# A change to a kernel

A Trainium2 kernel in raw Bass. Each change is traced through the code before it is run; then its result is given, and at the end why.

## The inputs

From the reference program:

~~~python
D_MODEL = 1024
BATCH = 1
SEQ = 512
DEPTH = 1
DEC_BATCH = 8
DEC_SEQ = 8
PAST_LEN = 4096
PAGE_SIZE = 128
N_META = 16
D_LRU = 1024
LRU_BLOCKS = 16
LRU_BW = D_LRU // LRU_BLOCKS
LRU_CONV = 4
LRU_C = 8.0
ML_HEADS = 4
D_ML = 1024
ML_DH = D_ML // ML_HEADS
MLSTM_CHUNK = 64
D_FF = 2816
FFN_CONV = 3
N_IN = D_LRU + 4 * D_ML + 2 * ML_HEADS + 2 * D_MODEL
EPS = 1e-6
kernel_name = "hawk_mlstm_parallel_gated_convffn_step"
~~~

The reference program's inputs, by name, type and shape:

~~~text
x_prompt: float32 [1, 512, 1024]
x_sample: float32 [8, 8, 1024]
state_lru_conv: float32 [1, 8, 3, 1024]
state_lru_h: float32 [1, 8, 1024]
state_mlstm_C: float32 [1, 8, 4, 256, 256]
state_mlstm_n: float32 [1, 8, 4, 256]
state_mlstm_m: float32 [1, 8, 4]
state_ffn_conv: float32 [1, 8, 2, 5632]
meta_tokens: float32 [16, 1024]
norm1_g: float32 [1, 1024]
w_in: float32 [1, 1024, 7176]
b_in: float32 [1, 7176]
lru_conv_w: float32 [1, 4, 1024]
lru_conv_b: float32 [1, 1024]
lru_w_r: float32 [1, 16, 64, 64]
lru_b_r: float32 [1, 1024]
lru_w_i: float32 [1, 16, 64, 64]
lru_b_i: float32 [1, 1024]
lru_lambda: float32 [1, 1024]
mlstm_head_g: float32 [1, 1024]
w_branch_a: float32 [1, 1024, 1024]
w_branch_b: float32 [1, 1024, 1024]
w_out: float32 [1, 1024, 1024]
norm2_g: float32 [1, 1024]
w_up: float32 [1, 1024, 5632]
ffn_conv_w: float32 [1, 3, 5632]
ffn_conv_b: float32 [1, 5632]
w_down: float32 [1, 2816, 1024]
final_g: float32 [1024]
~~~

## The kernel

This version passes the check below. Parts that the changes do not touch are left out, as marked.

~~~python
import numpy as np
import concourse.bass as bass
from concourse import mybir
from contextlib import ExitStack
F32 = mybir.dt.float32
F32R = mybir.dt.float32r
ALU = mybir.AluOpType
ACT = mybir.ActivationFunctionType
AX = mybir.AxisListType
ds = bass.ds
D = 1024
P = 128
KT = D // P
SEQ, META = 512, 16
TP = SEQ + META
NB, LS = 8, 8
T = TP + NB * LS
# ... lines 18 to 22 left out
TT = -(-T // P)
LAST = T - (TT - 1) * P
TAIL = LAST - NB * LS
NS = NB + 1
HEADS, DH = 4, 256
# ... lines 28 to 82 left out
LRU_TURN = (4, 6, 9, 11, 13, 15, 17, 19)
LRU_EXP = (5, 7, 10, 12, 14, 16, 18, 20)
LRU_ROOT = (6, 8, 12, 14, 16, 18, 21, 21)
LRU_SPLIT = (7, 9, 13, 15, 17, 19, 22, 23)
LRU_SWAP = (0, 6, 7, 9, 12, 14, 16, 18)
U0 = LW - 1
US = U0 + TP
UGR = LW - 1 + LS
UW = US + UGR * NB
UN = UW - (LW - 1)
UH = UN // 2
def proj_slot(h, n):
    return TILES["proj", h, n] % 2 if h else (T_HEAD0 + n) % 2
def main_tile(g):
    if g < 16:
        return T_U + g
    return TILES["proj", 0, g - 16] if g < 24 else T_WA + g - 24
TW = TT * P
# ... lines 101 to 115 stand in the diff
def z_of_keys(kappa):
    h, j = divmod(kappa, NKW)
    return NZ * h + (j + 1 if j < TT else TT + 4 * (j - TT + 1))
T_WB = T_NEXT
T_OUT = T_WB + 8
T_FFN = T_OUT + 8
T_FIN = T_FFN + 2 * B_HALF
FC_SET = P // 18
FC = -(-UPT // FC_SET)
TB = 4 * T
SLOT = 4 * HK * P
WS = P + 16
LINE = 256
SHIFT = 192
UP0 = FW - 1
US0 = UP0 + SEQ
UG = FW - 1 + LS
UW_F = US0 + UG * NS
CV_N = SEQ + UG * NB
# ... lines 135 to 148 left out
class Chain:
# ... lines 150 to 157 left out
    def link(self, ins):
        self(ins)
        self.wait()
    def loop(self, first, last, per, body):
        start = self.n
        with self.eng.Fori(first, last) as i:
# ... lines 164 to 166 left out
            assert self.n == per, (self.n, per)
# ... lines 168 to 174 left out
N0 = TP + PAIR
def flat(ap):
    return ap.rearrange("p o t -> p (o t)")
def hybrid_layer(nc, a, o):
    w_in, b_in = a["w_in"][0], a["b_in"][0]
    ctx = ExitStack()
    with ctx:
        base = 16512
        def sb(name, shape, off, dt=F32):
            return nc.alloc_sbuf_tensor_at(name, shape, dt, offset=base + off)
# ... lines 185 to 187 left out
        o_c = o_a + 16 * TB + LINE
        o_b = o_c + 8 * TB
        o_h = o_b + 8 * TB
        o_p = o_h + 85568
        SB_HEAD = 6 * TB + 10272 + 640
# ... lines 193 to 209 left out
        assert 4 * D * (TT - 1) <= 7 * TB
        x_tok = sb("x_tok", [P, TT, D], o_h)
        SB = SB_HEAD
# ... lines 213 to 215 left out
        assert 4 * D * TT + 128 * KT + 256 + 4 * P <= SB
        rrow = sb("rms_row", [P, T], o_h + 8 * TB)
# ... lines 218 to 220 left out
        k = head_slot("k", [P, 2, TW], 2 * TB)
        so = head_slot("sig_o", [P, 2, T], 2 * TB + 8 * TW)
        kt = head_slot("k_tok", [P, TT, DH], 4 * TB + 8 * TW)
        vt = head_slot("v_tok", [P, TT, VE], 4 * TB + 8 * TW + 5120)
        vl = [sb(f"v_lo{s}", [P, TT, VE], o_h + SB * s + 4 * TB + 8 * TW + 5120, F32R) for s in range(2)]
        assert 4 * TB + 8 * TW + 5120 + 4 * TT * VE <= SB
# ... lines 227 to 235 left out
        th = [sb("lru_tanh0", [P, UN], o_b + 6 * TB), sb("lru_tanh1", [P, UN], r + 40 * UN)]
        us = [sb("uc_swapped0", [P, UN], o_h + 2 * TB + 8 * TW), sb("uc_swapped1", [P, UN], o_h)]
# ... lines 238 to 241 left out
        qe = sb("q_e", [P, 2, T], r)
        cs = sb("c_sample", [P, 4, 2, DH], r + 2 * TB)
        cp0 = sb("c_prompt0", [P, 2, VE], r + 2 * TB + 8192)
        e1 = r + 2 * TB + 10272
        wt1 = sb("w_t1", [P, TW], e1 + TB)
        nt = sb("num_tok", [P, TT, VW], e1 + TB + 4 * TW)
        assert 2 * TB + 10272 + TB + 4 * TW + 4 * TT * VW <= 25152
        qz = sb("q_padded", [P, 2, NB, 32], r + 25152)
        vf = sb("v_feat", [P, 2, TW], r + 27200)
        ebcs = [sb("e_int0", [P, T], r + 32320), sb("e_int1", [P, T], e1)]
        assert 32320 + TB + 2 * SB <= 85568
        late = sb("c_late", [P, 2, 2, DH], o_h + 8 * TB)
        def state(h, idx):
            if idx < 4:
                return cs[:, idx]
            if idx < 6 and h + 1 == HEADS:
                return late[:, idx - 4]
            spare = hb[:, idx + 2] if idx < 6 else vf[:, idx - 6]
            return spare[:, 0:2 * DH].rearrange("p (i v) -> p i v", v=DH)
        end = [SLOT * n + 4 * (D if n < 2 else KT * WS) for n in range(6)]
        qn = sb("q_n", [P, 2, P], end[0])
        pt = sb("p_t", [P, P], end[1])
        nsq = sb("num_sq", [P, DH], end[1] + 512)
        kw = [sb(f"k_w{s}", [P, DH], end[2 + s]) for s in range(3)]
        kh = [sb(f"k_hi{s}", [P, DH], end[2 + s], F32R) for s in range(3)]
        pl = sb("p_lo", [P, P], end[1], F32R)
# ... lines 268 to 279 stand in the diff
        mh = shifted("mh", o_h + SB + LINE - 96)
        ml = shifted("ml", o_h + SB + LINE - 96 + 8 * TB)
        xsq = sb("x_sq", [P, 2, T], o_c)
        rbc = sb("rstd", [P, T], o_c + 2 * TB)
        fout = sb("f_out", [18 * FC_SET, FC, P], o_c + 3 * TB)
        gh = sb("gh", [P, HK, TD], o_h, F32R)
        gl = sb("gl", [P, HK, TD], o_h + HK * TB, F32R)
        r = o_h + 2 * HK * TB
        up = sb("up", [P, 2, UW_F], r)
        cv = sb("conv", [P, 2, CV_N + 4], r + 8 * UW_F)
        r += 8 * UW_F + 8 * (CV_N + 4)
        flast = sb("f_last", [P, UPT, 18], r)
        pr = sb("product", [P, TD], o_c + 3 * TB + 8 * D)
        whi3 = sb("whi_third", [P, HK * P], o_p - 2 * SLOT - 64, F32R)
        wlo3 = sb("wlo_third", [P, HK * P], o_p - SLOT - 64, F32R)
        assert r + 72 * UPT <= o_p - 2 * SLOT - 64
        gate_in_w = stage[:, 0, D + 296:D + 296 + 8 * KT].rearrange("p (k c) -> p k c", c=8)
        gate_z = sb("gate_z", [P, T], o_b + 7 * TB)
# ... lines 298 to 315 left out
        assert 16 * FIN + 4 * D * TT + 12 * TD <= 16 * TB + LINE
# ... lines 317 to 328 left out
        cp = [cp0, sb("c_prompt1", [P, 2, VE], r + 1312)]
# ... lines 330 to 345 left out
        hdram = nc.dram_tensor("head_rows", [DH, TW], F32, kind="Internal").ap()
        kdram, vdram = (nc.dram_tensor(n_, [TW, DH], F32, kind="Internal").ap() for n_ in ("key_rows", "value_rows"))
        mdram = nc.dram_tensor("merged_rows", [P, SPILL[2] - SPILL[0], T - M0], F32, kind="Internal").ap()
# ... lines 349 to 351 left out
        bank = ctx.enter_context(nc.psum_tensor("bank", [P, 4, 512], F32))
# ... lines 353 to 355 left out
        def Y(n):
            return bank[:, n % 2, 0:VE]
        def NU(n):
            return bank[:, n % 2, 400:432]
        ZP = bank[:, 2:4, 0:VE]
# ... lines 361 to 363 left out
        def of(z, t0=0, t1=T):
            return z[:, BEGIN + t0:BEGIN + t1]
        def of_down(z, t0, t1=T):
            return z[:, 512 - HALF_D + t0:512 - HALF_D + t1]
        def of_first(z, t0=0, t1=T):
# ... lines 369 to 417 left out
        scores, p_done = sem("scores"), sem("p_done")
# ... lines 419 to 421 left out
        qe_done, kw_done, y_done, y_evicted, z_done, z_evicted = (
            sem("qe_done"), sem("kw_done"), sem("y_done"), sem("y_evicted"), sem("z_done"),
            sem("z_evicted"))
# ... lines 425 to 427 left out
        head_hi, head_lo = sem("head_hi"), sem("head_lo")
# ... lines 429 to 459 left out
        def _(sp):
# ... lines 461 to 475 left out
            def load_tile(dst, sems, i):
# ... lines 477 to 479 left out
                elif i < TT - 1:
                    sp.dma_start(dst[:, i], xp[P * i - META:P * i - META + P]).then_inc(sems[i], 16)
                else:
                    sp.dma_start(dst[0:TAIL, i], xp[SEQ - TAIL:SEQ]).then_inc(sems[i], 16)
                    sp.dma_start(dst[TAIL:LAST, i], xs).then_inc(sems[i], 16)
            for i in range(2):
                load_tile(x_tok, x_in, i)
            load(1, 1, w_in, slice(0, P))
            load_tile(x_tok, x_in, 2)
            load(2, 0, w_in, slice(P, 2 * P))
# ... lines 490 to 497 left out
            for hf in range(2):
                lo_, hi_ = slice(BW * hf, BW * hf + BW), slice(BW - BW * hf, 2 * BW - BW * hf)
# ... lines 500 to 504 left out
            load(3, 1, w_in, slice(2 * P, 3 * P))
# ... lines 506 to 516 left out
            load(4, 0, w_in, slice(3 * P, 4 * P))
# ... lines 518 to 520 left out
            with nc.allow_non_contiguous_dma(reason="32 single values"):
                sp.dma_start(mst, a["state_mlstm_m"][0].rearrange("b h -> h b")).then_inc(gate_rows_in, 16)
            sp.wait_ge(w_lo, 3)
            load(5, 1, w_in, slice(4 * P, 5 * P))
# ... lines 525 to 528 left out
            def head_col(n):
                h, part, j = n // 8, PARTS[n % 8 // 2], n % 2
                return D * (1 + part) + DH * h + P * j
            def main_load(g):
                b = B_U + g
                sp.wait_ge(w_lo, b - 1)
                if g < 16:
                    c0 = P * g if g < 8 else COL_GA + P * (g - 8)
                    load(b, b % 2, w_in, slice(c0, c0 + P))
                elif g < 24:
                    c0 = head_col(g - 16)
                    load(b, b % 2, w_in, slice(c0, c0 + P))
                else:
                    load(b, b % 2, a["w_branch_a"][0], slice(P * (g - 24), P * (g - 24) + P))
# ... lines 543 to 572 left out
            load_tokens(0, vt[0][:, :, 0:DH], vdram, v_stored, vt_in[0])
# ... lines 574 to 578 left out
            def head_load(n):
# ... lines 580 to 585 left out
                load(b, b % 2, w_in, slice(c0, c0 + P))
            def c_load(h, idx):
                if h:
                    sp.wait_ge(c_out[idx], 16 * h)
                if h + 1 == HEADS and idx in (4, 5):
                    sp.wait_ge(z_evicted, NZ * (HEADS - 1))
                if h + 1 < HEADS and idx >= 6:
                    sp.wait_ge(kv_turned, 4 * (h + 2))
                sp.dma_start(state(h, idx), a["state_mlstm_C"][0, ORDER[idx], h].rearrange("(i p) v -> p i v", p=P)
                             ).then_inc(c_in[idx], 16)
            def c_store(h, idx):
                sp.wait_ge(z_evicted, NZ * h + TT + idx + 1)
                sp.dma_start(o["s_mlstm_C"][0, ORDER[idx], h].rearrange("(i p) v -> p i v", p=P), state(h, idx)
                             ).then_inc(c_out[idx], 16)
            def spread_load(h):
                s = h % 2
                if h >= 2:
                    sp.wait_ge(z_evicted, NZ * (h - 1))
# ... lines 604 to 611 left out
            def spill(f0, f1):
                sp.wait_ge(tile_evicted, T_WA + f1)
                sp.dma_start(mdram[:, f0 - SPILL[0]:f1 - SPILL[0]], merged[:, f0:f1, M0:]
                             ).then_inc(x_spill, 16)
            head_load(8)
            spill(SPILL[0], SPILL[1])
            head_load(9)
            spill(SPILL[1], SPILL[2])
# ... lines 620 to 624 left out
            with nc.allow_non_contiguous_dma(reason="32 single values"):
# ... lines 626 to 629 left out
            def next_load(h, j):
                if h + 1 < HEADS:
                    head_load(8 * (h + 2) + j)
                else:
                    sp.wait_ge(w_lo, B_WB + j - 1)
                    load(B_WB + j, (B_WB + j) % 2, wb, slice(P * j, P * j + P))
# ... lines 636 to 648 left out
            for h in range(HEADS):
                for n in range(2 if h else 3, 8):
                    if h and n == 3:
                        store_heads(h - 1)
                    elif h and n == 4:
# ... lines 654 to 669 left out
                sp.wait_ge(z_evicted, NZ * h + TT)
                sp.dma_start(o["p_mlstm_C"][0, 0, h].rearrange("(i p) v -> p i v", p=P), cp[h % 2][:, :, 0:DH]
                             ).then_inc(cp_out, 16)
                if h + 1 == HEADS:
                    sp.wait_ge(x_spill, 48)
                    sp.dma_start(merged[:, SPILL[0]:SPILL[2], M0:], mdram).then_inc(x_spill, 16)
# ... lines 676 to 678 left out
                if h + 1 < HEADS:
                    load_tokens(h + 1, vt[(h + 1) % 2][:, :, 0:DH], vdram, v_stored, vt_in[(h + 1) % 2])
# ... lines 681 to 689 left out
            for j in (2, 3):
                sp.wait_ge(w_lo, B_WB + j - 1)
                load(B_WB + j, (B_WB + j) % 2, wb, slice(P * j, P * j + P))
# ... lines 693 to 700 left out
            for i in range(2, 4):
                for j in range(2):
                    b = B_WB + 2 * i + j
                    sp.wait_ge(w_lo, b - 1)
                    load(b, (B_WB + j) % 2, wb, slice(256 * i + 128 * j, 256 * i + 128 * j + P))
# ... lines 706 to 775 left out
        def _(pool):
# ... lines 777 to 804 left out
            def lo(b, slot, n):
                pool.wait_ge(w_hi, b)
                pool.tensor_tensor(spaced(wlo[:, slot]), packed(stage[:, slot, 0:n]), spaced(whi[:, slot]).bitcast(F32),
                                   ALU.subtract).then_inc(w_lo, 1)
# ... lines 809 to 816 left out
            pool.tensor_tensor(spaced(wlo3), packed(stage[:, 1, 0:D]), spaced(whi3).bitcast(F32), ALU.subtract
# ... lines 818 to 832 left out
            for s in range(2):
                st(pool.memset(vl[s][:, 0:4, DH:VE].bitcast(F32), 0.0))
                st(pool.memset(vt[s][:, 4, DH:VE], 1.0))
# ... lines 836 to 842 left out
            for i in range(2 * B_HALF):
# ... lines 844 to 846 left out
                if i % B_HALF < 2 * HK:
                    pool.tensor_tensor(spaced(l_), packed(stage[:, b % 2, 0:D]), spaced(w_).bitcast(F32), ALU.subtract
                                       ).then_inc(w_lo, 1)
                else:
                    pool.tensor_tensor(l_, stage[:, b % 2, :], w_.bitcast(F32), ALU.subtract).then_inc(w_lo, 1)
        @block.scalar
        def _(act):
            st = Chain(act, act_step)
            def hi(b, slot, n, t, loaded):
# ... lines 856 to 858 left out
                act.activation(spaced(whi[:, slot]), packed(stage[:, slot, 0:n]), ACT.Copy).then_inc(w_hi, 1)
# ... lines 860 to 879 left out
            def square_tile(i):
                n = P if i < TT - 1 else LAST
# ... lines 882 to 886 left out
            def rms_of(i):
                n = P if i < TT - 1 else LAST
# ... lines 889 to 892 left out
            def scale_tile(i):
                n = P if i < TT - 1 else LAST
                act.wait_ge(rinv_done, i + 1)
                act.activation(x_scaled[i][0:n, :], x_tok[0:n, i], ACT.Copy, scale=rinv[0:n, i:i + 1]).then_inc(xs_act, 1)
            def xn_high(n):
                f, t0, t1 = job(n)
                act.wait_ge(tile_done, T_XN + (n + 1 if n >= 8 else n // 2 * 2 + 2))
                act.activation(xh[:, f, t0:t1], turned(n), ACT.Copy, scale=cols[:, C_N1 + f:C_N1 + f + 1]
                               ).then_inc(xn_hi, 1)
            def x_copy(n):
# ... lines 903 to 905 left out
                act.activation(x_raw[:, f, t0:t1], turned(n), ACT.Copy).then_inc(tile_evicted, 1)
            def columns(t, m0, m1):
                act.wait_ge(tile_done, t + 1)
                for m in range(m0, m1):
                    c0 = 0 if m else C_N2
                    ins = act.activation(cols[:, P * m + c0:P * m + ROWS[m]],
                                         wide[t % 2][:, P * (m - m0) + c0:P * (m - m0) + ROWS[m]], ACT.Copy)
# ... lines 913 to 919 left out
            act.activation(cols[:, C_N1:C_N1 + 8], ring_bank(3)[:, 0:8], ACT.Copy).then_inc(tile_evicted, 1)
# ... lines 921 to 939 left out
            act.activation(spaced(whi3), packed(stage[:, 1, 0:D]), ACT.Copy).then_inc(w_hi, 1)
# ... lines 941 to 949 left out
            act.activation(rms_rows[:, :], bank[0:TT, 0, 0:P], ACT.Copy).then_inc(rms_copied, 1)
# ... lines 951 to 973 left out
            def lru_split(p):
                act.wait_ge(lru_h, p + 1)
                st(act.activation(hh[:, p, 0:TP], uc[:, p, 0:TP], ACT.Copy))
                act.activation(hh[:, p, TP:T].rearrange("p (b l) -> p b l", l=LS),
                               uc_samples(p), ACT.Copy
# ... lines 979 to 995 left out
            def evict_u(g):
# ... lines 997 to 1000 left out
                st(act.activation(u[:, g, U0:US], of(z, 0, TP), ACT.Identity, bias=bias))
                act.wait_ge(tile_evicted, t)
                act.activation(u[:, g, US:UW].rearrange("p (b l) -> p b l", l=UGR)[:, :, LW - 1:],
                               of(z, TP).rearrange("p (b l) -> p b l", l=LS), ACT.Identity, bias=bias
# ... lines 1005 to 1011 left out
            def project(n):
# ... lines 1013 to 1015 left out
                if h == HEADS:
                    jj = n - 8 * HEADS
                    if jj == 0:
                        act.wait_ge(z_evicted, NZ * (HEADS - 1))
                    elif jj == 4:
# ... lines 1021 to 1034 left out
                elif part == 0:
# ... lines 1036 to 1047 left out
            def gate_evict():
# ... lines 1049 to 1051 left out
                act.activation(by_halves(gs[:, 1, :]), bank[32:32 + HEADS, 2:4, 0:T // 2], ACT.Copy
# ... lines 1053 to 1060 left out
            act.activation(by_halves(gate_z[:, :]), bank[:, 2:4, 0:T // 2], ACT.Copy).then_inc(gate_copied, 1)
            for g in range(RAW, 31):
# ... lines 1063 to 1070 left out
                elif g < 16:
# ... lines 1072 to 1075 left out
                elif g < 24:
                    project(g - 16)
                elif g == 24:
                    act.wait_ge(lc_done, 1)
                    st(act.activation(conv_out[:, :], bank2(0)[0:27, :], ACT.Copy))
                    act.activation(h_out[:, :], bank2(1)[0:72, 0:P], ACT.Copy).then_inc(lc_ready, 1)
            act.wait_ge(gt_done, 1)
            act.activation(guard, bank[:, 3, 0:4 * TT], ACT.Exp, scale=-1.0).then_inc(guard_ready, 1)
            spread(0)
            def squares(h, c):
                n = TT * h + c
                act.wait_ge(y_evicted, n + 1)
                if n:
                    act.wait_ge(sq_done, n)
                if h and c == 0:
                    act.wait_ge(var_done, h)
                act.activation(nsq[:, :], nt[:, c, 0:DH], ACT.Square, accum_out=nss[:, c:c + 1]).then_inc(sq_done, 1)
            def hb_split(f):
                act.activation(xh[:, f, M0:], hb[:, f, M0:], ACT.Copy).then_inc(hb_hi, 1)
            def norm_root(h):
                act.wait_ge(var_done, h + 1)
                act.activation(rtok, rtok, ACT.Sqrt).then_inc(root_done, 1)
            def value_hi(h):
                if h == 0:
                    act.wait_ge(x_spill, 48)
# ... lines 1101 to 1113 stand in the diff
            value_hi(0)
            for h in range(HEADS):
# ... lines 1116 to 1122 stand in the diff
                    project_hi(8 * (h + 1) + n)
                    if n == 7 and h + 1 < HEADS:
                        value_hi(h + 1)
                    if n == 5 and h + 1 < HEADS:
                        spread(h + 1)
                    if 1 <= n <= TT:
                        squares(h, n - 1)
                    if n == 6:
                        norm_root(h)
                    if n == 7 and h + 1 == HEADS:
                        for f in range(6):
                            act.wait_ge(x_free, f // 2 + 1)
                            act.wait_ge(head_done, f + 1)
                            hb_split(f)
                    project(8 * (h + 1) + n)
            act.wait_ge(tile_done, T_WB)
            for f in (6, 7):
                act.wait_ge(head_done, 2 * (HEADS - 1) + f - 5)
                hb_split(f)
            hi(B_WB + 1, (B_WB + 1) % 2, D, T_WB, loads_of(B_WB + 1))
            def wb_pair(i):
                for j in range(2):
# ... lines 1145 to 1149 left out
                    act.activation(flat(mh[:, ds(f, 1), M0:]), flat(merged[:, ds(f, 1), M0:]), ACT.Copy).then_inc(m_hi, 1)
            wb_pair(0)
            act.wait_ge(n_turned, 1)
            act.activation(n_rows[:, :], by[0:72, 0:P], ACT.Copy).then_inc(n_ready, 1)
# ... lines 1154 to 1156 left out
            def ffn_hi(i):
# ... lines 1158 to 1161 left out
                if i % B_HALF < 2 * HK:
                    act.activation(spaced(ffn_weight(i)[0]), packed(stage[:, b % 2, 0:D]), ACT.Copy).then_inc(w_hi, 1)
                else:
                    act.activation(ffn_weight(i)[0], stage[:, b % 2, :], ACT.Copy).then_inc(w_hi, 1)
            def out_pair(i, final=False):
                for j in range(2):
# ... lines 1168 to 1176 left out
                    act.activation(flat(xh[:, ds(f, 1), M0:]), flat(resid[:, ds(f, 1), M0:]), ACT.Copy,
# ... lines 1178 to 1187 left out
            for h in range(2):
# ... lines 1189 to 1192 left out
                def product_hi(k_):
                    act.wait_ge(prod_done, HK * h + k_ + 1)
                    act.activation(gh[:, k_], pr[:, :], ACT.Copy).then_inc(g_hi, 1)
# ... lines 1196 to 1209 left out
                else:
                    def square(m):
# ... lines 1212 to 1217 left out
                        act.activation(resid[:, m, META:], resid[:, m, META:], ACT.Copy,
# ... lines 1219 to 1227 left out
                    st(act.activation(flat(fout[:, 0:full]), bank2(0)[0:18 * FC_SET, 0:P * full], ACT.Copy))
                    st.wait()
                    act.activation(fout[0:rest, full], bank2(0)[0:rest, P * full:P * full + P], ACT.Copy
# ... lines 1231 to 1238 left out
            def part_square(m, part):
# ... lines 1240 to 1243 left out
                if m == 6:
                    act.wait_ge(fin_sq, 7 + 2 * part)
                    act.activation(resid[:, 6, t0:t1], resid[:, 6, t0:t1], ACT.Copy, scale=cols[:, C_FG + 6:C_FG + 7]
# ... lines 1247 to 1251 left out
            def scaled_rows(part):
                act.wait_ge(fin_rms, part + 1)
                for j, i in enumerate(final_tiles[part]):
                    n = P if i < TT - 1 else TD - SEQ
                    act.wait_ge(fin_turned, part * (TT - LATE) + j + 1)
                    act.activation(y[0:n, i, 6 * P:D], final(i)[0:n], ACT.Copy, scale=rmsf[0:n, i:i + 1]).then_inc(y_act, 1)
# ... lines 1258 to 1266 left out
        def _(dve):
# ... lines 1268 to 1271 left out
            def square_tile(i, count):
                n = P if i < TT - 1 else LAST
# ... lines 1274 to 1279 left out
            def invert(i):
                n = P if i < TT - 1 else LAST
                dve.wait_ge(rms_done, i + 1)
                dve.reciprocal(rinv[0:n, i:i + 1], rms[0:n, i:i + 1]).then_inc(rinv_done, 1)
            def scale_tile(i, c0, c1):
                n = P if i < TT - 1 else LAST
# ... lines 1286 to 1289 left out
            def xn_low(n):
                f, t0, t1 = job(n)
                dve.wait_ge(xn_hi, n + 1 if n >= 8 else n // 2 * 2 + 2)
                mul_add(xl[:, f, t0:t1], turned(n), cols[:, C_N1 + f:C_N1 + f + 1], xh[:, f, t0:t1].bitcast(F32),
                        ALU.mult, ALU.subtract).then_inc(xn_lo, 1)
# ... lines 1295 to 1369 left out
            sam = slice(TP, T)
# ... lines 1371 to 1383 left out
            def lru_scan(p):
# ... lines 1385 to 1393 left out
                st(cpy(hlast[:, :, p], x[:, TP - 1:UN:UGR]))
            def lru_lo(p):
# ... lines 1396 to 1398 left out
                st(tt(hl[:, p, 0:TP], x[:, 0:TP], hh[:, p, 0:TP].bitcast(F32), ALU.subtract))
                st.wait()
                st.link(tt(rest.rearrange("p (b l) -> p b l", l=LS),
                           uc_samples(p), hh[:, p, TP:T].bitcast(F32).rearrange("p (b l) -> p b l", l=LS),
                           ALU.subtract))
                cpy(hl[:, p, TP:T], rest).then_inc(lru_lo_, 1)
# ... lines 1405 to 1412 left out
            def gates_log():
                log1p_rest(yy, s3, s4, s5, LSE_MID)
                st.link(ts(yy, f_, 0.0, None, ALU.min))
                st.link(tt(f_, yy, s3, ALU.subtract))
# ... lines 1417 to 1428 left out
            def gates_rows():
                A, M, Bc = yy, s4, s3
                st(dve.memset(gq[0:96 + HEADS, TP + PAIR:TW], 0.0))
                st.link(tt(A, Bc, M, ALU.subtract))
# ... lines 1433 to 1435 left out
                st(tt(gq[32:32 + HEADS, 0:N0], ig[:, 0:N0], Bc[:, 0:N0], ALU.subtract))
                st(tt(late_pairs(gq[32:32 + HEADS, N0:TW]), grouped(ig[:, N0:T], PAIR), grouped(Bc[:, N0:T], PAIR),
                      ALU.subtract))
                st(cpy(gq[96:96 + HEADS, 0:N0], M[:, 0:N0]))
                st(cpy(late_pairs(gq[96:96 + HEADS, N0:TW]), grouped(M[:, N0:T], PAIR)))
            def gates_inter():
                A, M = yy, s4
                st(cpy(gq[64:64 + HEADS, 0:P], A[:, 0:P]))
                for c in range(1, TT):
                    e = P * c + (P if c < 4 else TAIL)
                    st(ts(gq[64:64 + HEADS, P * c:e], A[:, P * c:e], M[:, P * c - 1:P * c], None, ALU.add))
# ... lines 1447 to 1449 left out
                st(cpy(mout, M[:, TP - 1:T:LS]))
# ... lines 1451 to 1468 left out
            for g in range(3, 24):
# ... lines 1470 to 1482 left out
                elif g == 20:
                    gates_log_first()
                elif g == 22:
                    log1p_terms(s4, s5, LSE_TERMS - 1, LSE_MID)
                elif g == 23:
# ... lines 1488 to 1523 left out
            def hb_rest(f):
                dve.wait_ge(hb_hi, f + 1)
                tt(xl[:, f, M0:], hb[:, f, M0:], xh[:, f, M0:].bitcast(F32), ALU.subtract).then_inc(hb_lo, 1)
            def turn_blocks(h, src, n):
                dve.wait_ge(tile_evicted, TILES["proj", h, n] + 1)
                if n == 3:
                    dve.wait_ge(k_stored, 16 * 8 * (h + 1))
                elif h > 1:
                    dve.wait_ge(ht_stored, 16 * 8 * (h - 1))
                for j in range(2):
                    dve.transpose(turn_tmp[j], src[:, j, :]).then_inc(kv_turned, 1)
            def gated_head(h):
                dve.wait_ge(ht_in, 48 * (h + 1))
                for f in (2 * h, 2 * h + 1):
                    mul_add(hb[:, f, M0:], hb[:, f, M0:], cols[:, C_HG + f:C_HG + f + 1], so[h % 2][:, f % 2, M0:],
                            ALU.mult, ALU.mult).then_inc(head_done, 1)
            for h in range(HEADS):
                s = h % 2
                ebc, cpr = ebcs[s], cp[s]
                def queries():
                    dve.wait_ge(tile_evicted, TILES["proj", h, 5] + 1)
# ... lines 1545 to 1551 stand in the diff
                    if h == 0:
                        st.wait()
                    for p in range(2):
                        at = PAIR + LS * p
                        tt(qz[:, :, p:NB:2, at:at + LS],
                           q[s][:, :, TP:T].rearrange("p i (j l) -> p i j l", l=PAIR)[:, :, :, LS * p:LS * p + LS],
                           ebc[:, TP:T].rearrange("p (i j l) -> p i j l", i=1, l=PAIR)[:, :, :, LS * p:LS * p + LS]
                           .to_broadcast([P, 2, NB // 2, LS]), ALU.mult).then_inc(qe_done, 1)
                    dve.wait_ge(qe_done, 6 * h + 4)
                    for p in range(2):
                        at = PAIR + LS * p
                        tt(qn[:, :, :].rearrange("p i (j l) -> p i j l", l=2 * PAIR)[:, :, :, at:at + LS],
                           qz[:, :, p:NB:2, at:at + LS],
                           nst[:, 1 + p:NS:2, 2 * h:2 * h + 2].rearrange("p j (i o) -> p i j o", o=1)
                           .to_broadcast([P, 2, NB // 2, LS]), ALU.mult).then_inc(qe_done, 1)
# ... lines 1567 to 1578 stand in the diff
                    tt(cl[:, :, :], cpr[:, :, :], ch[:, :, :].bitcast(F32), ALU.subtract).then_inc(head_lo, 1)
                for c in range(TT):
                    n, kap = TT * h + c, NZ * h + c
                    w = wt[s][:, P * c:P * c + P]
                    dve.wait_ge(scores, n + 1)
                    dve.wait_ge(w_done, n + 1)
# ... lines 1585 to 1597 stand in the diff
                        dve.wait_ge(kw_done, kappa + 1)
                        mul_add(kl[:, :], kt[s][:, c], wcol, kh[kappa % 3][:, :].bitcast(F32), ALU.mult, ALU.subtract
                                ).then_inc(head_lo, 1)
                    def prob_low():
                        dve.wait_ge(head_hi, his(h, "probs", c))
                        tt(pl[:, :], pt[:, :], ph[:, :].bitcast(F32), ALU.subtract).then_inc(head_lo, 1)
                    def update_prompt():
                        dve.wait_ge(z_done, kap + 1)
                        last_ = P * c + (P if c < 4 else TAIL) - 1
                        if c == 0:
                            if h >= 2:
                                dve.wait_ge(cp_out, 16 * (h - 1))
                            cpy(cpr[:, :, :], ZP).then_inc(z_evicted, 1)
                            return
                        dve.wait_ge(z_evicted, kap)
                        mul_add(cpr[:, :, :], cpr[:, :, :], ebc[:, last_:last_ + 1], ZP).then_inc(z_evicted, 1)
                    def update_sample(idx):
                        dve.wait_ge(z_done, kap + idx + 2)
                        C, col = state(h, idx).rearrange("p i v -> p (i v)"), TP + LS * ORDER[idx] + LS - 1
                        mul_add(C, C, ebc[:, col:col + 1], bank[:, idx % 4]).then_inc(z_evicted, 1)
                    def y_evict():
                        dve.wait_ge(y_done, n + 1)
                        cpy(nt[:, c, :], Y(n)[:, 0:VW]).then_inc(y_evicted, 1)
                    if c == 0:
                        dve.wait_ge(kt_in[s], moved(h))
                    if c < 4:
                        if c == 0:
                            value_low()
                        prob_low()
                        keys(c, w[:, P - 1:P])
                        if c == 0:
                            queries()
                        else:
                            query_low(c)
                        if c == 1:
                            sample_queries()
                        elif c == 2 and h + 1 < HEADS:
                            mask_add(h + 1)
                        elif c == 3:
                            if h + 1 < HEADS:
                                turn_blocks(h + 1, k[(h + 1) % 2], 1)
                            if h:
                                gated_head(h - 1)
# ... lines 1641 to 1647 stand in the diff
                        at = PAIR + LS * p + LS - 1
                        st.link(dve.tensor_reduce(wsum[:, p:p + 1], w[:, at:P:2 * PAIR], axis=AX.X, op=ALU.add))
                        keys(TT + p, wsum[:, p:p + 1])
                    update_prompt()
                    nall = nst[:, 1:NS, 2 * h:2 * h + 2]
                    dec = ebc[:, TP + LS - 1:T:LS].rearrange("p (b o) -> p b o", o=1)
                    st.link(tt(ntmp, nall, dec.to_broadcast([P, NB, 2]), ALU.mult))
                    dve.wait_ge(y_done, n + 1)
                    st(tt(nall.rearrange("p (j b) i -> p j b i", b=2), ntmp.rearrange("p (j b) i -> p j b i", b=2),
                          NU(n).rearrange("p (i j b) -> p j b i", i=2, j=4)[:, :, 2:4, :], ALU.add))
                    dve.wait_ge(z_evicted, kap + 1)
                    st(cpy(nst[:, 0, 2 * h:2 * h + 2], cpr[:, :, DH]))
                    st.wait()
                    y_evict()
                    den = nt[:, :, DH]
                    dve.wait_ge(guard_ready, 1)
                    dve.wait_ge(y_evicted, n + 1)
                    st.link(mul_add(ng, den, -1.0, den, ALU.mult, ALU.max))
# ... lines 1666 to 1668 left out
                    mul_add(rtok, nss, 1.0 / DH, ng, ALU.mult, ALU.add).then_inc(var_done, 1)
                    for idx in range(4):
                        update_sample(idx)
                    def scale_tokens():
                        dve.wait_ge(root_done, h + 1)
                        st.link(dve.reciprocal(rtok, rtok))
                        for i in range(TT):
                            ts(nt[:, i, 0:DH], nt[:, i, 0:DH], rtok[:, i:i + 1], None, ALU.mult).then_inc(nt_scaled, 1)
# ... lines 1677 to 1705 left out
            tt(spaced(wlo[:, b % 2]), packed(stage[:, b % 2, 0:D]), spaced(whi[:, b % 2]).bitcast(F32), ALU.subtract).then_inc(w_lo, 1)
            def wb_pair(i):
                for j in range(2):
# ... lines 1709 to 1716 left out
                    tt(flat(ml[:, ds(f, 1), M0:]), flat(m_), flat(mh[:, ds(f, 1), M0:]).bitcast(F32), ALU.subtract
# ... lines 1718 to 1733 left out
            def out_pair(i, more=True):
                for j in range(2):
# ... lines 1736 to 1741 left out
                    mul_add(flat(xl[:, ds(f, 1), M0:]), flat(r_), cols[:, ds(f + C_N2, 1)],
                            flat(xh[:, ds(f, 1), M0:]).bitcast(F32), ALU.mult, ALU.subtract).then_inc(x2_lo, 1)
# ... lines 1744 to 1762 left out
            for h in range(2):
                def evict_up(k_, j):
# ... lines 1765 to 1768 left out
                    st(tt(grouped(U[:, US0:UW_F - UG], UG)[:, :, FW - 1:], grouped(of(z, TP), LS),
                          grouped(rbc[:, TP:T], LS), ALU.mult))
                    tt(U[:, 0:US0], of(z, M0, TP), rbc[:, M0:TP], ALU.mult).then_inc(tile_evicted, 1)
# ... lines 1772 to 1776 left out
                def conv(k_, j):
                    ft = k_ + HK * h + UPT // 2 * j
                    U, c_ = up[:, j], cv[:, j, 0:CV_N]
                    w = [cols[:, C_FCW[m] + ft:C_FCW[m] + ft + 1] for m in range(FW)]
                    bias = cols[:, C_FCB + ft:C_FCB + ft + 1]
                    st.link(ts(c_, U[:, 0:CV_N], w[0], bias, ALU.mult, ALU.add))
                    st.link(mul_add(c_, U[:, 1:1 + CV_N], w[1], c_))
                    ins = mul_add(c_, U[:, 2:2 + CV_N], w[2], c_)
# ... lines 1785 to 1796 left out
                def product_lo(k_):
                    dve.wait_ge(g_hi, HK * h + k_ + 1)
                    tt(gl[:, k_], pr[:, :], gh[:, k_].bitcast(F32), ALU.subtract).then_inc(g_lo, 1)
# ... lines 1800 to 1875 left out
        def _(pe):
# ... lines 1877 to 1906 left out
            def turn(n, i):
                f, t0, t1 = job(n)
                m = P if i < TT - 1 else LAST
# ... lines 1910 to 1923 left out
            def gate_products():
                pe.wait_ge(w_lo, 4)
                pe.wait_ge(tile_evicted, T_U + 2)
                for hf in range(2):
                    for kk in range(KT):
                        j = kk % 4
                        last = pe.matmul(bank[32 * j:32 * j + 32, 2 + hf, 0:T // 2], gate_w[:, kk, :],
                                         x_raw[:, kk, T // 2 * hf:T // 2 * hf + T // 2], start=kk < 4, stop=kk >= 4,
                                         tile_position=(0, 32 * j), skip_group_check=True)
# ... lines 1933 to 1997 left out
            def lru_gates(p):
# ... lines 1999 to 2013 left out
                A, B = slice(0, BW), slice(BW, P)
                for hf in range(2):
                    c_ = slice(UH * hf, UH * hf + UH)
                    for g, k_, m_ in ((0, A, A), (0, B, B), (1, A, B), (1, B, A)):
                        x_ = us[p % 2][k_, c_] if g else uc[k_, p, c_]
                        last = pe.matmul(bank[m_, 2 * g + hf, 0:UH], bd[g][k_, p, m_], x_, start=True, stop=True,
                                         tile_position=(k_.start, m_.start), skip_group_check=True)
                last.then_inc(lru_ps, 1)
            for g in range(RAW + 1, 16):
                if g in LRU_TURN:
                    lru_gates(LRU_TURN.index(g))
                elif g == 3:
# ... lines 2026 to 2042 left out
            for n in range(8):
                if 16 + n in LRU_TURN:
                    lru_gates(LRU_TURN.index(16 + n))
                fill(0, n)
            for f in range(8):
# ... lines 2048 to 2054 left out
                elif f == 6:
# ... lines 2056 to 2062 left out
            pe.wait_ge(gt_ready, 1)
            pe.wait_ge(guard_ready, 1)
            pe.wait_ge(qz_zero, 1)
            for h in range(HEADS):
                s = h % 2
                def mix(m):
                    last = fill(h + 1, 5 + m // 4, range(2 * m % KT, 2 * m % KT + 2))
                    if h + 1 == HEADS and m in (8, 9, 10):
                        last.then_inc(x_free, 1)
                def score(c):
                    n = TT * h + c
                    if n >= 2:
                        pe.wait_ge(p_done, n - 1)
                    if h and c == 0:
                        pe.wait_ge(z_evicted, NZ * h)
                    for jj in range(2):
                        last = pe.matmul(X(n), chunk(k[s], jj, c), q[s][:, jj, P * c:P * c + P] if c < 4 else windows(q[s][:, jj, P * c:T]), start=jj == 0, stop=jj == 1,
                                         skip_group_check=True)
# ... lines 2081 to 2112 stand in the diff
                        pe.wait_ge(kw_done, kappa + 1)
                        if c:
# ... lines 2115 to 2130 stand in the diff
                            last = across(P * c, P, True)
                        last.then_inc(y_done, 1)
                        outer()
                        return
                    w = wt[s][:, P * c:TW]
                    pe.wait_ge(kt_in[s], moved(h))
                    for ii in range(2):
                        pe.matmul(NU(n)[:, 16 * ii:16 * ii + 16], kt[s][:, c, P * ii:P * ii + P], w[:, LS - 1:P:LS],
                                         start=False, stop=True, skip_group_check=True)
                    mix(0)
                    across(P * c, LAST, False)
                    outer()
                    mix(1)
                    mix(2)
                    for ii in range(2):
                        pe.matmul(Y(n)[:, DH:VW], qn[:, ii, :], ones[:, 0:1], start=False, stop=False,
                                  skip_group_check=True)
                    for idx in range(NB):
                        pe.wait_ge(c_in[idx], 16 * (h + 1))
                    for g in range(2):
                        for ii in range(2):
                            for j in range(4):
                                last = pe.matmul(Y(n)[32 * j:32 * j + 32, 0:DH], qz[:, ii, ORDER[4 * g + j], :],
                                                 state(h, 4 * g + j)[:, ii, :], start=False, stop=g == 1 and ii == 1,
                                                 tile_position=(0, 32 * j), skip_group_check=True)
                    last.then_inc(y_done, 1)
                    def outers(g):
                        kappa = NKW * h + TT + g
                        pe.wait_ge(kw_done, kappa + 1)
                        for ii in range(2):
                            for j in range(4):
                                rows_ = slice(32 * j, 32 * j + 32)
                                lz = pe.matmul(bank[:, j, DH * ii:DH * ii + DH], kw[kappa % 3][rows_, P * ii:P * ii + P],
                                               vt[s][rows_, c, 0:DH], start=True, stop=True, tile_position=(32 * j, 0),
                                               skip_group_check=True)
                                if ii:
                                    lz.then_inc(z_done, 1)
# ... lines 2168 to 2170 left out
                    pe.wait_ge(z_evicted, kap + 1)
# ... lines 2172 to 2174 left out
                    pe.wait_ge(z_evicted, kap + 5)
                    outers(1)
                    def turn_back(j):
                        pe.wait_ge(nt_scaled, TT * (h + 1))
                        pe.wait_ge(z_evicted, kap + 7 + 2 * j)
# ... lines 2180 to 2192 left out
                for c in range(TT):
                    values(c)
# ... lines 2195 to 2200 left out
            pe.wait_ge(z_evicted, NZ * HEADS)
# ... lines 2202 to 2219 left out
            def ffn_begin(n):
# ... lines 2221 to 2224 left out
                elif ffn_bank(n) < 2:
# ... lines 2226 to 2267 left out
            def sums(buf, part, start=True, stop=True):
                for j, i in enumerate(final_tiles[part]):
                    last = pe.matmul(fsum[part][:, j:j + 1], buf[:, META + P * i:META + P * i + P], ones[:, 0:1],
                                     start=start and j == 0, stop=stop, skip_group_check=True)
# ... lines 2272 to 2306 left out
_OUTS = [("y_prompt", (1, SEQ, D)), ("y_sample", (NB, LS, D)),
         ("p_lru_conv", (1, 1, 3, D)), ("p_lru_h", (1, 1, D)), ("p_mlstm_C", (1, 1, HEADS, DH, DH)),
         ("p_mlstm_n", (1, 1, HEADS, DH)), ("p_mlstm_m", (1, 1, HEADS)), ("p_ffn_conv", (1, 1, 2, 2 * FF)),
         ("s_lru_conv", (1, NB, 3, D)), ("s_lru_h", (1, NB, D)), ("s_mlstm_C", (1, NB, HEADS, DH, DH)),
         ("s_mlstm_n", (1, NB, HEADS, DH)), ("s_mlstm_m", (1, NB, HEADS)), ("s_ffn_conv", (1, NB, 2, 2 * FF))]
# ... lines 2312 to 2325 left out
~~~

## The check

Each version is built for the chip and then run in the instruction-level simulator with its race detector on. The run must end, and the outputs must be finite and agree with the reference within bounds. A version can fail by a data race, a semaphore race, a deadlock, NaN or inf, wrong values, a read of memory that it has not written, or a refusal by the build. The simulator fills memory that was never written with NaN and refuses most reads of bytes that still belong to an earlier tile. The race detector takes semaphore waits and drains, with what follows from them, as order. Queue order serves between TensorE's matmuls and transposes, except in the row-tile case below; on another engine it does not order a compute instruction's write after an earlier compute instruction's read, whatever the distance. It also counts as data races, when nothing orders them, two engines on one PSUM bank and 32-partition quadrant, reads included; two matmuls from different row tiles of one tiling mode into one bank and quadrant; and two Pool instructions in which different Q7 cores both read or both write the same 16 partitions, the cores being counted from each operand's start partition. A wait on an engine's compute instruction covers its earlier compute instructions. Most reads of SBUF or PSUM bytes last written under another tensor's name are refused, padding included.

## Change 1, to the kernel above

~~~diff
--- before.py
+++ after.py
@@ -101,15 +101,15 @@
 PAIR = 2 * LS
 VW = DH + 1
 VE = DH + 2
-SPILL = (2, 6, 7)
+SPILL = (1, 6, 7)
 def his(h, what, c=0):
     if c == 0:
-        return 11 * h + ("values", "probs").index(what) + 1
-    return 11 * h + 3 * c + ("state", "probs", "queries").index(what)
+        return 14 * h + ("values", "probs").index(what) + 1
+    return 14 * h + 3 * c + ("state", "probs", "queries").index(what)
 def lows(h, what, c=0):
     if c == 0:
-        return 15 * h + ("values", "probs", "keys").index(what) + 1
-    return 15 * h + 4 * c + ("state", "probs", "keys", "queries").index(what)
+        return 20 * h + ("values", "probs", "keys").index(what) + 1
+    return 20 * h + 4 * c + ("state", "probs", "keys", "queries", "values").index(what)
 ORDER = (0, 2, 4, 6, 1, 3, 5, 7)
 NKW, NZ = TT + 2, TT + NB
 C_SLOTS = NB
@@ -268,12 +268,13 @@
         ph = sb("p_hi", [P, P], o_h + 2 * SB, F32R)
         ql = sb("q_lo", [P, 2, T], o_h + 2 * SB, F32R)
         spill_at = o_c + SPILL[0] * TB
-        vh = sb("v_hi", [P, 4, VE], spill_at, F32R)
-        ch = sb("c_hi", [P, 2, VE], spill_at + 4128, F32R)
-        cl = sb("c_lo", [P, 2, VE], spill_at + 6208, F32R)
-        kl = sb("k_lo", [P, DH], spill_at + 8288, F32R)
-        qh = [sb(f"q_hi{n}", [P, 2, P], spill_at + 9312 + 1024 * n, F32R) for n in range(2)]
-        assert 9312 + 2048 <= (SPILL[2] - SPILL[0]) * TB
+        vh = sb("v_hi", [P, TT, VE], spill_at, F32R)
+        vl4 = sb("v_lo_last", [P, VE], spill_at + 12416, F32R)
+        ch = sb("c_hi", [P, 2, VE], spill_at + 5184, F32R)
+        cl = sb("c_lo", [P, 2, VE], spill_at + 7264, F32R)
+        kl = sb("k_lo", [P, DH], spill_at + 9344, F32R)
+        qh = [sb(f"q_hi{n}", [P, 2, P], spill_at + 10368 + 1024 * n, F32R) for n in range(2)]
+        assert 12416 + 4 * VE <= (SPILL[2] - SPILL[0]) * TB
         n_rows = sb("n_rows", [72, P], end[0] + 1024)
         mask = sb("mask", [P, 2, P], end[5])
         gbs = sb("sig_gb", [P, 8, T], o_h)
@@ -1101,13 +1102,14 @@
                 else:
                     act.wait_ge(z_done, NZ * (h - 1) + TT)
                 act.wait_ge(vt_in[h % 2], moved(h))
-                act.activation(vh[:, :, 0:DH], vt[h % 2][:, 0:4, 0:DH], ACT.Copy).then_inc(head_hi, 1)
+                act.activation(vh[:, :, 0:DH], vt[h % 2][:, :, 0:DH], ACT.Copy).then_inc(head_hi, 1)
             def prob_hi(h, c):
                 act.wait_ge(p_done, TT * h + c + 1)
                 act.activation(ph[:, :], pt[:, :], ACT.Copy).then_inc(head_hi, 1)
             def query_hi(h, c):
                 act.wait_ge(qe_done, 6 * h + 2)
-                act.activation(qh[c % 2][:, :, :], qe[:, :, P * c:P * c + P], ACT.Copy).then_inc(head_hi, 1)
+                m = P if c < 4 else LAST
+                act.activation(qh[c % 2][:, :, 0:m], qe[:, :, P * c:P * c + m], ACT.Copy).then_inc(head_hi, 1)
             def state_hi(h, c):
                 act.wait_ge(z_evicted, NZ * h + c + 1)
                 act.activation(ch[:, :, :], cp[h % 2][:, :, :], ACT.Copy).then_inc(head_hi, 1)
@@ -1116,7 +1118,7 @@
                 for n in range(8):
                     if n == 0:
                         prob_hi(h, 0)
-                    elif n < 4:
+                    elif n < TT:
                         state_hi(h, n - 1)
                         prob_hi(h, n)
                         query_hi(h, n)
@@ -1545,7 +1547,7 @@
                     dve.wait_ge(e_done, h + 1)
                     if h == 0:
                         dve.wait_ge(qz_zero, 1)
-                        st.link(dve.memset(qe[:, :, TP:T], 0.0))
+                    st.link(dve.memset(qe[:, :, TP:T], 0.0))
                     for j in range(2):
                         tt(qe[:, j, P:TP], q[s][:, j, P:TP], ebc[:, P:TP], ALU.mult).then_inc(qe_done, 1)
                 def sample_queries():
@@ -1567,12 +1569,17 @@
                 def value_low():
                     if h == 0:
                         dve.wait_ge(x_spill, 48)
+                        st(dve.memset(vl4[:, DH:VE].bitcast(F32), 0.0))
                         st.link(dve.memset(vh[:, :, DH:VE].bitcast(F32), 1.0))
                     dve.wait_ge(head_hi, his(h, "values"))
-                    tt(vl[s][:, 0:4, 0:DH], vt[s][:, 0:4, 0:DH], vh[:, :, 0:DH].bitcast(F32), ALU.subtract).then_inc(head_lo, 1)
+                    tt(vl[s][:, 0:4, 0:DH], vt[s][:, 0:4, 0:DH], vh[:, 0:4, 0:DH].bitcast(F32), ALU.subtract
+                       ).then_inc(head_lo, 1)
+                def last_value_low():
+                    tt(vl4[:, 0:DH], vt[s][:, 4, 0:DH], vh[:, 4, 0:DH].bitcast(F32), ALU.subtract).then_inc(head_lo, 1)
                 def query_low(c):
                     dve.wait_ge(head_hi, his(h, "queries", c))
-                    tt(ql[:, :, P * c:P * c + P], qe[:, :, P * c:P * c + P], qh[c % 2][:, :, :].bitcast(F32), ALU.subtract
+                    m = P if c < 4 else LAST
+                    tt(ql[:, :, P * c:P * c + m], qe[:, :, P * c:P * c + m], qh[c % 2][:, :, 0:m].bitcast(F32), ALU.subtract
                        ).then_inc(head_lo, 1)
                 def state_low(c):
                     dve.wait_ge(head_hi, his(h, "state", c + 1))
@@ -1585,13 +1592,13 @@
                     if n:
                         dve.wait_ge(y_done, n)
                     tt(pt[:, :], w, X(n), ALU.mult).then_inc(p_done, 1)
-                    if 1 <= c < 4:
+                    if c:
                         state_low(c - 1)
                     def keys(j, wcol):
                         kappa = NKW * h + j
                         if kappa >= 3:
                             dve.wait_ge(z_done, z_of_keys(kappa - 3))
-                        if j >= 4:
+                        if j > 4:
                             ts(kw[kappa % 3][:, :], kt[s][:, c], wcol, None, ALU.mult).then_inc(kw_done, 1)
                             return
                         ts(kh[kappa % 3][:, :], kt[s][:, c], wcol, None, ALU.mult).then_inc(kw_done, 1)
@@ -1641,7 +1648,10 @@
                         y_evict()
                         update_prompt()
                         continue
+                    prob_low()
                     keys(c, w[:, TAIL - 1:TAIL])
+                    query_low(c)
+                    last_value_low()
                     if h + 1 < HEADS:
                         turn_blocks(h + 1, vf, 3)
                     for p in range(2):
@@ -2081,32 +2091,20 @@
                     last.then_inc(scores, 1)
                 def values(c):
                     n, kap = TT * h + c, NZ * h + c
-                    if c < 4:
-                        pe.wait_ge(head_lo, lows(h, "probs", c))
-                    else:
-                        pe.wait_ge(p_done, n + 1)
+                    pe.wait_ge(head_lo, lows(h, "probs" if c < 4 else "values", c))
+                    v_low = vl[s][:, c, :] if c < 4 else vl4[:, :]
                     if n >= 2:
                         pe.wait_ge(y_evicted, n - 1)
                     def three(z, a_hi, a_lo, b_hi, b_lo, start, stop):
                         for m, (a_, b_) in enumerate(((a_hi, b_hi), (a_hi, b_lo), (a_lo, b_hi))):
                             last = pe.matmul(z, a_, b_, start=start and m == 0, stop=stop and m == 2, skip_group_check=True)
                         return last
-                    if c < 4:
-                        last = three(Y(n), ph[:, :], pl[:, :], vh[:, c, :], vl[s][:, c, :], True, c == 0)
-                    else:
-                        last = pe.matmul(Y(n), pt[:, :], vt[s][:, c, :], start=True, stop=False, skip_group_check=True)
+                    last = three(Y(n), ph[:, :], pl[:, :], vh[:, c, :], v_low, True, c == 0)
                     def across(t0, M, done):
-                        if c < 4:
-                            pe.wait_ge(head_lo, lows(h, "queries", c))
-                            for ii in range(2):
-                                last = three(Y(n), qh[c % 2][:, ii, :], ql[:, ii, t0:t0 + M], ch[:, ii, :], cl[:, ii, :],
-                                             False, done and ii == 1)
-                            return last
-                        pe.wait_ge(qe_done, 6 * h + 6)
-                        pe.wait_ge(z_evicted, kap)
+                        pe.wait_ge(head_lo, lows(h, "queries", c))
                         for ii in range(2):
-                            last = pe.matmul(Y(n)[0:M], qe[:, ii, t0:t0 + M], cp[s][:, ii, :], start=False,
-                                             stop=done and ii == 1, skip_group_check=True)
+                            last = three(Y(n)[0:M], qh[c % 2][:, ii, 0:M], ql[:, ii, t0:t0 + M], ch[:, ii, :], cl[:, ii, :],
+                                         False, done and ii == 1)
                         return last
                     def outer():
                         kappa = NKW * h + c
@@ -2115,16 +2113,10 @@
                             pe.wait_ge(z_evicted, kap)
                         elif h:
                             pe.wait_ge(z_evicted, NZ * h)
-                        if c < 4:
-                            pe.wait_ge(head_lo, lows(h, "keys", c))
-                            for ii in range(2):
-                                c_ = slice(P * ii, P * ii + P)
-                                lz = three(ZP[:, ii], kh[kappa % 3][:, c_], kl[:, c_], vh[:, c, :], vl[s][:, c, :], True, True)
-                            lz.then_inc(z_done, 1)
-                            return
+                        pe.wait_ge(head_lo, lows(h, "keys", c))
                         for ii in range(2):
-                            lz = pe.matmul(ZP[:, ii], kw[kappa % 3][:, P * ii:P * ii + P], vt[s][:, c, :],
-                                           start=True, stop=True, skip_group_check=True)
+                            c_ = slice(P * ii, P * ii + P)
+                            lz = three(ZP[:, ii], kh[kappa % 3][:, c_], kl[:, c_], vh[:, c, :], v_low, True, True)
                         lz.then_inc(z_done, 1)
                     if c < 4:
                         if c:
~~~

### Trace

1. Hunks in order.
- `SPILL` (2,6,7) becomes (1,6,7): `spill_at`, `mdram`, `spill`, the restore of `merged`. `his` stride 11 to 14, `lows` stride 15 to 20 with a "values" entry.
- `vh` grows to `TT` chunks, `vl4` is new, `ch`, `cl`, `kl`, `qh` move.
- `value_hi` copies all chunks; `query_hi` uses width `m`.
- The ScalarE loop runs `state_hi`, `prob_hi`, `query_hi` for n = 4 too.
- `memset(qe[:, :, TP:T])` runs for every head.
- `value_low` sets `vl4[:, DH:VE]`; `last_value_low` is new; `query_low` uses `m`.
- `state_low` and the split `keys` path extend to c = 4.
- Chunk 4 gains `prob_low`, `query_low`, `last_value_low`.
- TensorE uses `three` for c = 4 in `values`, `across`, `outer`; waits on `p_done`, `qe_done`, `z_evicted` go.

2. Numbers. TP = 528, T = 592, TT = 5, LAST = 80, TAIL = 16, TB = 2368, VE = 258, NZ = 13, NKW = 7.

3. Layout from `spill_at`. `vh` 0–5160, `ch` 5184–7248, `cl` 7264–9328, `kl` 9344–10368, `qh` 10368–12416, `vl4` 12416–13448. The limit is 6 × 2368 = 14208, so the assert holds and nothing overlaps. `spill(1, 6)` and `spill(6, 7)` remain two DMAs, so the count of 48 on `x_spill` is unchanged, and `mdram` sizes itself from `SPILL`. The first wait, `tile_evicted >= T_WA + 6`, covers tile 1. Whether later TensorE work touches `merged[:, 1]` during the heads lies in lines left out.

4. `head_hi` per head: values 1, probs(0) 2, then state, probs, queries for c = 1..4 at 3–14. `his(h,"queries",4)` = 12 + 2 = 14, equal to the stride. `value_hi(h+1)` at n = 7 gives 15 = 14 + 1.

5. `head_lo` per head: values 1, probs 2, keys 3; c = 1 gives 4–7; c = 3 gives 12–15; c = 4 gives state 16, probs 17, keys 18, queries 19, `last_value_low` 20. `lows(h,"values",4)` = 16 + 4 = 20. `keys(TT + p)` has j = 5, 6, takes `j > 4` and adds nothing. The stride 20 agrees.

6. Can chunk 4 deadlock? TensorE waits for `head_lo` 20 at the top of `values(4)`. VectorE needs `head_hi` 12, 13, 14, which ScalarE gives at n = 4 after `project(8(h+1)+3)`. That needs fill 3, while the TensorE work after the wait is `mix(0..)`, tiles `5 + m // 4`. Tile 3 is not behind the wait in the printed lines. `state_hi(h,3)` needs `z_evicted` 13h + 4, given by `update_prompt` of c = 3 before VectorE enters c = 4. `keys(4)` waits for the z of chunk 1, long done. The chain completes.

7. Removed waits. `p_done` and `z_evicted >= kap` guarded `pt` and `cp[s]`; TensorE now reads `ph`, `pl`, `ch`, `cl`, covered by `head_lo` 20. `qe_done >= 6h + 6` guarded `qz` and `qn`; their writers in `sample_queries` stand earlier on VectorE than the instruction giving 20, and a wait on an engine's compute instruction covers its earlier compute instructions.

8. `ch` rewrite at c = 4. `update_prompt` of c = 3 follows `y_evict` (`y_done >= n + 1`), so TensorE has read `ch` before `state_hi` writes it. `cl` is written after `y_done >= n`. `ph` is written after `p_done`, which follows the same wait. `qh[0]` was last read at c = 2, also behind `y_done`. All closed.

9. `vh[:, 4]` and `vl4`. `value_hi(h+1)` waits `z_done >= NZ*h + TT`, the `outer` of chunk 4, which follows `head_lo` 20; both readers of `vh[:, 4]` are done. `last_value_low` reads `vh` after `his(h,"values")`. The `vl4` memset precedes `st.link`. `vh[:, :, DH:VE]` = 1.0 matches the pool's `vt[s][:, 4, DH:VE]` = 1.0.

10. `ql` and `ph` share `o_h + 2*SB`. `ph` is bytes 0–512, `ql` row 0 columns 0–127; `query_low(4)` writes columns 512–591, clear of it.

11. Why the memset now repeats: which bytes are `ql` and `pl`? r is set in lines left out, but `32320 + TB + 2 * SB <= 85568` places `qe` at r behind the two head slots, at `o_h + 2*SB`, where `ql` and `ph` sit. So `query_low` works in place, like `pl` on `pt`, both at `end[1]`. `query_low(4)` overwrites `qe[:, :, 512:592]`, including 528–591, under the name `q_lo`, and the memset restores the name `q_e` each head. Is it ordered after TensorE's read of head h−1? It follows the `pt` write behind `y_done >= n`. After VectorE's own write? That gave 19, TensorE waited 20, then `y_done`. Before `query_hi`? `st.link`, then the products giving `qe_done` 6h + 2. Closed.

12. Names of `kw`/`kh`. Slot kappa % 3: h = 0 gives kappa 4 `kh[1]`, 5 `kw[2]`, 6 `kw[0]`; each reader uses the name just written. Reuse waits `z_of_keys(kappa - 3)`: kappa 7 waits z 5, the `outer` of chunk 4. `kl` at c = 4 is written after `y_done >= n`; was `outer(3)`, which comes after that increment, finished? `update_prompt` of c = 3 waited `z_done >= kap + 1` earlier on VectorE, which orders it.

13. `pt` at the next chunk. After `prob_low` at c = 4, the next head's `tt(pt…)` waits `y_done >= n`, the final increment of chunk 4, after the `three` reading `pl`. ScalarE's read of `pt` is behind `head_hi` 13.

14. Does `vt[s][:, 4]` survive for `outers`? The low part goes to `vl4`, not in place, so the fp32 chunk stays intact under its name. `vt[h%2][:, 4, 0:DH]` read on all 128 partitions by ScalarE is the range TensorE read before, with K = 128.

15. PSUM flags. `Y(n)`: only the first matmul of `three` starts; `across` adds on partitions 0–79. `NU(n)` at columns 400–431 is written with `start=False` after that start cleared the bank's bits; by the Trainium skill's page "PSUM — Partial Sum Buffer" such a write overwrites. `Y` covers columns 0–257 only, so those bits stay clear. `ZP[:, ii]` lie in banks 2 and 3, one start each.

16. Legality. `across` now has float32r stationary operands of 80 columns, `qh[0][:, ii, 0:80]` and `ql[:, ii, 512:592]`, moving width 258. The same PSUM page reports float32r matmuls and M = 70 among measured cases; on a float32r limit for M = 80 the Trainium skill does not say. The `vl4` memset goes through `bitcast(F32)`.

17. Weighing. Counts, names and byte ranges agree, and no printed line yields a fault. The riskiest new accesses are the in-place `query_low(4)` and the repeated memset, closed by `dve.wait_ge(y_done, n)` and `st.link`, and the wider spill, closed by `x_spill >= 48`. Residual doubt lies in the M = 80 float32r matmul and the unprinted users of `merged[:, 1]`. The version should pass.

Verdict before the run: it passes the check (chance of passing: 66 in 100).

### Result

The version passed the check.

## Why change 1 passed

A near version read memory that it had not written, or went out of bounds:

~~~text
RuntimeError: Attempt to read data for sbuf tensor q_e_96 (id: 53) accessed memory that's potentially conflicting with
  - q_lo_117 (line 184, 
~~~

From that version to this one:

~~~diff
--- before.py
+++ after.py
@@ -1548,5 +1548,5 @@
                     if h == 0:
                         dve.wait_ge(qz_zero, 1)
-                        st.link(dve.memset(qe[:, :, TP:T], 0.0))
+                    st.link(dve.memset(qe[:, :, TP:T], 0.0))
                     for j in range(2):
                         tt(qe[:, j, P:TP], q[s][:, j, P:TP], ebc[:, P:TP], ALU.mult).then_inc(qe_done, 1)
~~~

The change makes `query_low` run for c = 4, where it writes `ql[:, :, P * c:P * c + m]` with m = `LAST` = 80, columns 512 to 591. `ql` (`q_lo`) stands at `o_h + 2 * SB`, and the near version's message shows that its bytes overlap those of `q_e`. `queries()` rewrites only `qe[:, j, P:TP]`, columns 128 to 527, so columns 528 to 591 stay under the name `q_lo` after head 0.

`query_hi(h, 4)` reads `qe[:, :, P * c:P * c + m]` over those columns. The check's rule decides the case: most reads of bytes last written under another tensor's name are refused. In the near version the memset stands under `if h == 0`, so the refused read of `q_e_96` against `q_lo_117` is likely `query_hi(1, 4)`; the message names the tensors, not the instruction. The original kernel was safe because `query_low` ran only for c = 1 to 3, columns 128 to 511.

`st.link(dve.memset(qe[:, :, TP:T], 0.0))` for every head rewrites them as `q_e`. It follows `dve.wait_ge(y_done, n)` and precedes the products giving `qe_done` 6h + 2. The stale values are likely zeros (0 minus 0), so harm on a chip from the near version is not shown (not run).

The trace in hindsight. The forecast was right. Step 11 decided it: it found the in-place write of columns 512 to 591 under `q_lo` and the repeated memset with its ordering. Step 11 inferred the address of `qe` from an assert, r being set in left-out lines; the near version's message confirms the overlap. Step 3 (users of `merged[:, 1]`) and step 6 (the place of fill 3) leaned partly on left-out lines. The pass settles, for the build and the simulator only, the wider spill and the float32r matmuls with M = 80; on a chip they are not run.

To carry over. When an in-place split such as `ql` over `qe` is extended to more columns, list the columns now left under the second name, and check that a write under the first name covers them on every trip of the loop before the next read, including writes guarded by `if h == 0`.
